# A change to a kernel

A Trainium2 kernel in Tile for eight cores. Each change is traced through the code before it is run; then its result is given, and at the end why.

## The inputs

From the reference program:

~~~python
D_MODEL = 2048
BATCH = 1
SEQ = 512
DEPTH = 1
RW_HEADS = 16
RW_HEAD = 64
RW_DIM = RW_HEADS * RW_HEAD
DECAY_LORA = 96
ICLR_LORA = 96
GATE_LORA = 256
GN_EPS = 64e-5
ATT_HEADS = 16
ATT_KV_HEADS = 4
ATT_GROUP = ATT_HEADS // ATT_KV_HEADS
ATT_HEAD = 64
ATT_Q_DIM = ATT_HEADS * ATT_HEAD
ATT_KV_DIM = ATT_KV_HEADS * ATT_HEAD
WINDOW = 128
BLOCK = 128
D_FF = 5632
CONV_W = 3
RMS_EPS = 1e-6
NEG_BIG = -1e30
RW_SHIFT_COLS = 3 * RW_DIM + DECAY_LORA + ICLR_LORA + GATE_LORA
ATT_COLS = ATT_Q_DIM + 2 * ATT_KV_DIM
GATE_COLS = 2 * D_MODEL
IN_COLS = RW_SHIFT_COLS + ATT_COLS + GATE_COLS
kernel_name = "hybrid_rwkv7_swa_gated_convffn"
_drawn_inputs = setup_float32
def setup_float32(seed: int = 0) -> dict:
    key = jax.random.key(0)
    ks = jax.random.split(key, 26)
    f32 = jnp.float32
    L = DEPTH
    nrm = lambda k, shape, s: jax.random.normal(k, shape, f32) * s
    return {
        "x": nrm(ks[0], (BATCH, SEQ, D_MODEL), 1.0),
        "norm1_g": 1.0 + nrm(ks[1], (L, D_MODEL), 0.02),
        "w_in": nrm(ks[2], (L, D_MODEL, IN_COLS), D_MODEL ** -0.5),
        "rw_mu": jax.random.uniform(ks[3], (L, RW_SHIFT_COLS), f32),
        "rw_w0": jax.random.uniform(ks[4], (L, RW_DIM), f32, -6.0, -1.0),
        "rw_w2": nrm(ks[5], (L, DECAY_LORA, RW_DIM), 0.1 * DECAY_LORA ** -0.5),
        "rw_a0": nrm(ks[6], (L, RW_DIM), 0.5),
        "rw_a2": nrm(ks[7], (L, ICLR_LORA, RW_DIM), ICLR_LORA ** -0.5),
        "rw_g2": nrm(ks[8], (L, GATE_LORA, RW_DIM), GATE_LORA ** -0.5),
        "rw_k_k": 0.85 + nrm(ks[9], (L, RW_DIM), 0.02),
        "rw_k_a": 1.0 + nrm(ks[10], (L, RW_DIM), 0.02),
        "rw_r_k": nrm(ks[11], (L, RW_HEADS, RW_HEAD), 0.1),
        "rw_gn_w": 1.0 + nrm(ks[12], (L, RW_DIM), 0.02),
        "rw_gn_b": nrm(ks[13], (L, RW_DIM), 0.02),
        "q_norm_g": 1.0 + nrm(ks[14], (L, ATT_HEAD), 0.02),
        "k_norm_g": 1.0 + nrm(ks[15], (L, ATT_HEAD), 0.02),
        "attn_sinks": nrm(ks[16], (L, ATT_HEADS), 0.5),
        "w_branch": nrm(ks[17], (L, RW_DIM + ATT_Q_DIM, D_MODEL), RW_DIM ** -0.5),
        "w_out": nrm(ks[18], (L, D_MODEL, D_MODEL), D_MODEL ** -0.5),
        "norm2_g": 1.0 + nrm(ks[19], (L, D_MODEL), 0.02),
        "w_up": nrm(ks[20], (L, D_MODEL, 2 * D_FF), D_MODEL ** -0.5),
        "conv_w": nrm(ks[21], (L, CONV_W, 2 * D_FF), CONV_W ** -0.5),
        "conv_b": nrm(ks[22], (L, 2 * D_FF), 0.02),
        "w_down": nrm(ks[23], (L, D_FF, D_MODEL), D_FF ** -0.5),
    }
def setup_float32(seed=0):
    import zlib
    import numpy as np
    out = dict(_drawn_inputs(seed))
    spreads = {}
    factors = {'norm1_g': 4.031,
     'rw_w2': 64.0,
     'rw_k_k': 200.0,
     'rw_k_a': 8.0,
     'rw_gn_w': 200.0,
     'rw_gn_b': 200.0,
     'q_norm_g': 200.0,
     'k_norm_g': 200.0,
     'attn_sinks': 31.4,
     'norm2_g': 32.272,
     'conv_b': 32.296}
    for name, (base, spread) in spreads.items():
        noise = np.random.default_rng([zlib.crc32(name.encode()), seed]).standard_normal(out[name].shape)
        drawn = base * np.exp(spread * noise) if base else spread * noise
        out[name] = __import__('jax').numpy.asarray(drawn.astype(out[name].dtype))
    for name, factor in factors.items():
        out[name] = (out[name] * factor).astype(out[name].dtype)
    return out
def setup_inputs():
    return {k: jnp.asarray(v).astype(jnp.bfloat16) for k, v in setup_float32(0).items()}
~~~

## The kernel

This version passes the check below. Parts that the changes do not touch are left out, as marked.

~~~python
import itertools
import math
import numpy as np
import ml_dtypes
import concourse.bass as bass
from concourse import mybir
BF = mybir.dt.bfloat16
F32 = mybir.dt.float32
ALU = mybir.AluOpType
ACT = mybir.ActivationFunctionType
AX = mybir.AxisListType
G8 = [list(range(8))]
CORES = ("core_a", "core_b", "hbm")
NEG = -1e30
T = 512
HT = 256
LN_C = -0.5 * math.exp(-0.5)
def input_shard_spec():
    last2 = (None, CORES)
    last3 = (None, None, CORES)
    mid3 = (None, CORES, None)
    return {
        "w_branch": last3, "w_out": last3, "w_down": last3,
        "rw_w0": last2, "rw_a0": last2, "rw_k_k": last2, "rw_k_a": last2,
        "rw_gn_w": last2, "rw_gn_b": last2, "rw_r_k": mid3,
        "rw_w2": last3, "rw_a2": last3, "rw_g2": last3,
        "attn_sinks": last2, "norm2_g": last2,
    }
def _consts():
    p = np.arange(128)
    same = (p[:, None] // 64) == (p[None, :] // 64)
# ... lines 32 to 48 left out
def kernel(tc, ins, outs):
    nc = tc.nc
    V, S, P, TE, SY = nc.vector, nc.scalar, nc.gpsimd, nc.tensor, nc.sync
# ... lines 52 to 64 left out
    ):
# ... lines 66 to 69 left out
        def big(shape, dt, name, kb):
            return bp.tile(list(shape), dt, name=name, tag=name, offset=int(kb * 1024))
        def mmt(shape=(128, 512), dt=F32):
            return pmm.tile(list(shape), dt, tag="mm", name="mmps")
        def rwt(shape=(128, 512), dt=F32):
            return prw.tile(list(shape), dt, tag="rw", name="rwps")
        def att_t(shape=(128, 512), dt=F32):
            return pat.tile(list(shape), dt, tag="at", name="atps")
        cb = kp.tile([128, 898], BF, name="cb")
        ident_t = kp.tile([128, 128], BF, name="ident")
# ... lines 80 to 83 left out
        eyef = kp.tile([128, 128], F32, name="eyef")
        vg = kp.tile([16, 128], BF, name="vg")
        va = kp.tile([7, 128], BF, name="va")
        vn = kp.tile([4, 128], BF, name="vn")
        vm = kp.tile([4, 128], BF, name="vm")
# ... lines 89 to 96 left out
        lw2 = kp.tile([120, 2, 128], BF, name="lw2")
        la2 = kp.tile([120, 3, 128], BF, name="la2")
        lg2 = kp.tile([120, 5, 128], BF, name="lg2")
# ... lines 100 to 103 left out
        alb = kp.tile([128, 2, 256], F32, name="alb")
        snk = kp.tile([128, 2], BF, name="snk")
        xo = kp.tile([128, 4, 256], BF, name="xo")
        vb = kp.tile([44, 128], BF, name="vb")
# ... lines 108 to 122 left out
        def some(n):
            for _ in range(n):
                tiny.pop(0)()
# ... lines 126 to 155 left out
        def load(out, in_):
            d = SY.dma_start(out=out, in_=in_)
            if len(bulk) >= 3:
                tc.add_manual_dep(d.ins, bulk[-3].ins.name,
                                  mybir.DependencyInfo(mybir.DependencyClass.Sync, mybir.DependencyReason.DATA))
            bulk.append(d)
            return d
# ... lines 163 to 180 left out
        vcol = kp.tile([128, 32], F32, name="vcol")
# ... lines 182 to 185 left out
        rmask = kp.tile([128, HT], F32, name="rmask")
# ... lines 187 to 189 left out
        rstd = kp.tile([128, T], F32, name="rstd")
        ssq = kp.tile([128, 4, 2], F32, name="ssq")
        ssm = kp.tile([128, 4], F32, name="ssm")
        junk = big([128, 1024], BF, "junk", 138)
        junk2 = big([128, 1024], BF, "junk2", 106)
        mhalf = kp.tile([128, 8], F32, name="mhalf")
        V.memset(mhalf[:], -0.5)
        half = kp.tile([128, 1], F32, name="half")
        V.memset(half[:], 0.5)
        lnc = kp.tile([128, 1], F32, name="lnc")
        V.memset(lnc[:], LN_C)
        def rsq_bcast(src, n, scale, add, name, alloc=rwt, gap=1.7, pin=None):
            s = kp.tile([128, 8], F32, name="rsq", tag="rsq" + name, bufs=1)
# ... lines 203 to 205 left out
            else:
                V.tensor_scalar(sv, src, scale, add, op0=ALU.mult, op1=ALU.add)
            last["pow" + name] = P.tensor_tensor(sv, sv, mhalf[:, 0:2 * n], op=ALU.pow)
            if n > 1:
                X = kp.tile([128, n // 2, 2, 128], F32, name="rsx", tag="rsx" + name[0], bufs=1)
# ... lines 211 to 229 left out
        def after(op, what):
            tc.add_manual_dep(op.ins, last[what].ins.name, mybir.DependencyInfo(
                mybir.DependencyClass.NoSync, mybir.DependencyReason.SCHED_ONLY))
        def run(g):
            for _ in g:
                pass
        def xsq(t, c, eng):
            xc = xs[:, t, c * 1024:c * 1024 + 1024]
            if eng is V:
                return V.tensor_tensor_reduce(junk2[:], xc, xc, 1.0, 0.0, op0=ALU.mult, op1=ALU.add, accum_out=ssq[:, t, c:c + 1])
            else:
                return S.activation(junk[:], xc, ACT.Square, accum_out=ssq[:, t, c:c + 1])
        def xprep(h):
            for k4 in range(4):
                ps = (rwt if h or k4 > 1 else att_t)((128, 4, HT), BF)
                for kk in range(4):
                    for j in range(2):
# ... lines 247 to 268 left out
        def xprep1():
            pss = [rwt((128, 4, HT), BF) for _ in range(4)]
            for j in range(2):
                js = slice(j * 128, j * 128 + 128)
# ... lines 273 to 287 left out
        def xrstd(h):
            V.tensor_tensor(ssm[:, 2 * h:2 * h + 2], ssq[:, 2 * h:2 * h + 2, 0], ssq[:, 2 * h:2 * h + 2, 1], op=ALU.add)
            (ps,) = yield from rsq_bcast(ssm[:, 2 * h:2 * h + 2], 1, 1.0 / 2048, 1e-6, "x", att_t, 0.0, "mm" if h else "xp")
            op = S.copy(rstd[:, h * HT:(h + 1) * HT], ps)
            if h:
                after(op, "sq")
# ... lines 294 to 298 left out
        vx = kp.tile([128, 12], F32, name="vx")
# ... lines 300 to 303 left out
        V.tensor_copy(vcol[:, 16:20], vps[:])
        V.tensor_scalar(vx[:, 0:4], vcol[:, 16:20], -1.0, 1.0, op0=ALU.mult, op1=ALU.add)
        def vectors():
            vps = rwt((128, 7), BF)
            TE.transpose(vps[:], va[0:7, :], ident[0:7, 0:7])
            V.tensor_copy(vcol[:, 20:27], vps[:])
            V.tensor_scalar(vx[:, 4:6], vcol[:, 20:22], 0.5, None, op0=ALU.mult)
            V.tensor_scalar(vx[:, 6:7], k_a, -1.0, 1.0, op0=ALU.mult, op1=ALU.add)
        def vectors2():
            vps = att_t((128, 4), BF)
            TE.transpose(vps[:], vn[:], ident[0:4, 0:4])
            V.tensor_copy(vcol[:, 27:31], vps[:])
            V.tensor_scalar(vx[:, 7:8], vcol[:, 29:30], 0.125, None, op0=ALU.mult)
        def zmm(w, h, m=128, off=0, mark="z"):
            ps = (att_t if mark == "l1" or w is w_k and h else mmt)((128, HT))
            for k in range(16):
                last[mark] = last["mm"] = TE.matmul(ps[0:m, :], w[:, k, off:off + m], hT[:, k, h * HT:(h + 1) * HT], start=k == 0, stop=k == 15)
                if w is w_r and not h and k == 8 or w is w_k and h and not k:
                    after(last["mm"], "ss")
                if k % 4 == 3 and k < 15:
                    yield 0.53
            return ps
        zlast = kp.tile([128, 5], F32, name="zlast")
        V.memset(zlast[:], 0.0)
        hs = lambda h: slice(h * HT, (h + 1) * HT)
        zshift = {n: [kp.tile([128, HT], F32 if n == "k" else BF, name=f"zs_{n}{h}") for h in range(2)] for n in "rkvl"}
        def zrw(n, w, h, mu, om, m=128):
            ps = yield from zmm(w, h, m)
            zevac(n, ps, h, mu, om)
            yield 0.53
        LR = slice(64, 120)
        def zevac(n, ps, h, mu, om, R=slice(0, 128)):
            z = kp.tile([128, 1 + HT], F32, name="zb", tag="zb", bufs=2)
# ... lines 337 to 339 left out
            t = kp.tile([128, HT], F32, name="zt", tag="zt", bufs=2)
            op = S.activation(t[R, :], z[R, 1:1 + HT], ACT.Copy, scale=om[R])
            if n == "r" and not h:
                after(op, "th")
            last["zs" + n] = V.scalar_tensor_tensor(zshift[n][h][R, :], z[R, 0:HT], mu[R], t[R, :], op0=ALU.mult, op1=ALU.add)
            if n == "l":
                V.tensor_tensor(zshift[n][h][0:64, :], ps[0:64, :], rstd[0:64, hs(h)], op=ALU.mult)
            if not h:
                V.tensor_copy(zlast[R, i:i + 1], z[R, HT:HT + 1])
            done.add((n, h))
        def gather(out, src, pat, stream, **kw):
            with tc.collective(replica_groups=G8, shared_outs=[out], sems=1, stream=stream) as cc:
                (recv,) = cc.sems
                inc = cc.remote_dma_broadcast_einops(out, src, remote_sem=recv, repeat=pat, **kw)
                cc.wait_inc(recv, inc, acquire=[out])
        lall = [big([120, 8, HT], BF, f"lall{h}", 4 * h) for h in range(2)]
        zr, zk, zv = zshift["r"], zshift["k"], zshift["v"]
        done = set()
        zk_g = lambda h: zrw("k", w_k, h, mu_k, om_k)
        zr_g = lambda h: zrw("r", w_r, h, mu_r, om_r)
        zv_g = lambda h: zrw("v", w_v, h, mu_v, om_v)
        def grab(g):
            while True:
                try:
                    next(g)
                except StopIteration as e:
                    return e.value
        xr = xrstd(1)
        def lora(h, mid):
            ps_l = grab(zmm(w_l, h, 120, 0, f"l{h}"))
            mid()
            zevac("l", ps_l, h, mu_l, om_l, LR)
            gather(lall[h][:], zshift["l"][h][0:120, :], "R p f -> S p R f", "l")
        xp1 = xprep1()
        def mid0():
            next(xp1)
            run(xrstd(0))
        lora(0, mid0)
        run(xp1)
        next(xr)
        rp_cm = tc.sbuf_pool(name="rwkv", bufs=1)
        rp = rp_cm.__enter__()
        pb = kp.tile([128, 8, 65], F32, name="pb")
        V.memset(pb[:, :, 0:1], 1.0)
        MQ = kp.tile([128, 8, 2, 128], BF, name="MQ")
        P.memset(MQ[:], 0.0)
        Hs = [None] + [kp.tile([128, 128], BF, name=f"H{c}", tag="H", bufs=3) for c in range(1, 9)]
        omine = [kp.tile([128, 2, HT], BF, name=f"omine{h}") for h in range(2)]
        orw = [big([128, 8, HT], BF, f"orw{h}", 4 * h) for h in range(2)]
        oat = [big([128, 8, HT], BF, f"oat{h}", 8 + 4 * h) for h in range(2)]
        def rf(name, dt=F32, shape=(128, HT), bufs=1):
            return rp.tile(list(shape), dt, name=name, tag=name, bufs=bufs)
        def c4(ap):
            return ap.rearrange("p (c t) -> p c t", t=64)
        gcol = kp.tile([128, 1], F32, name="gcol")
        def rwkv(h):
            la = lall[h]
            def r0(name, dt, kb):
                return rf(name, dt) if h else big([128, HT], dt, name + "_0", kb)
            th = rf("th", BF, (120, 2, HT))
            last["th"] = S.activation(th[:], la[:, 0:2, :], ACT.Tanh)
            k, r, v = zk[h], zr[h], zv[h]
            sq = rf("sq", BF)
            last["sq"] = S.activation(sq[:], k[:], ACT.Square, scale=k_k)
            if not h:
                after(last["sq"], "th")
            yield 1.5
            wa = rwt((128, 2, HT))
            op = TE.matmul(wa[:, 0, :], lw2[:, 0, :], th[:, 0, :], start=True, stop=False)
            if not h:
                after(op, "xt")
            TE.matmul(wa[:, 0, :], lw2[:, 1, :], th[:, 1, :], start=False, stop=True)
            TE.matmul(wa[:, 1, :], la2[:, 0, :], la[:, 1, :], start=True, stop=False)
            TE.matmul(wa[:, 1, :], la2[:, 1, :], la[:, 2, :], start=False, stop=False)
            last["wa"] = TE.matmul(wa[:, 1, :], la2[:, 2, :], la[:, 3, :], start=False, stop=True)
            ss = rwt((128, 2, 2))
            for j in range(2):
                last["ss"] = op = TE.matmul(ss[:, j, :], sq[:, j * 128:(j + 1) * 128], hsel, start=True, stop=True)
                if not h:
                    after(op, "wa")
            sm4 = rf("sm4", F32, (128, 4))
            V.tensor_scalar(sm4[:], ss[:].rearrange("p j d -> p (j d)"), 1e-24, None, op0=ALU.max)
            tw = rf("kb")
            S.activation(tw[:], wa[:, 0, :], ACT.Tanh, scale=0.5, bias=w0h)
            ta = rf("rn")
            S.activation(ta[:], wa[:, 1, :], ACT.Tanh, scale=0.5, bias=a0h)
            lw = rf("lw")
            S.activation(lw[:], tw[:], ACT.Identity, scale=LN_C, bias=lnc[:, 0:1])
            a = rf("a")
            S.activation(a[:], ta[:], ACT.Identity, scale=0.5, bias=half[:, 0:1])
            L = rf("L")
            last["L"] = V.tensor_tensor_scan(L[:], rmask[:], lw[:], 0.0, op0=ALU.mult, op1=ALU.add)
            pbh = pb[:, 4 * h:4 * h + 4, :]
            S.activation(pbh[:, :, 1:65], c4(L[:]), ACT.Exp)
            eN = rf("eN")
            last["eN"] = S.activation(eN[:], L[:], ACT.Exp, scale=-1.0)
            Pc, Pp, Pt = pbh[:, :, 64:65], pbh[:, :, 0:64], pbh[:, :, 1:65]
            (rn,) = yield from rsq_bcast(sm4[:], 2, 1.0, 0.0, "k", rwt, 2.2, "mm")
            while ("r", h) not in done:
                yield 0.5
            kkn = rf("kkn")
            V.scalar_tensor_tensor(kkn[:], k[:], k_k, rn, op0=ALU.mult, op1=ALU.mult)
            AR = big([128, 2, HT], BF, f"AR{h}", 46.5 if h else 105)
            V.scalar_tensor_tensor(c4(AR[:, 0, :]), c4(kkn[:]), -1.0, Pp, op0=ALU.mult, op1=ALU.mult)
            V.tensor_tensor(c4(AR[:, 1, :]), c4(r[:]), Pt, op=ALU.mult)
            kb = rf("kb")
            V.tensor_tensor(kb[:], kkn[:], a[:], op=ALU.mult)
            BK = big([128, 2, HT], F32, f"BK{h}", 108)
            V.tensor_tensor(BK[:, 0, :], kb[:], eN[:], op=ALU.mult)
            af = rf("lw")
            op = P.tensor_scalar(af[:], a[:], k_a, omka, op0=ALU.mult, op1=ALU.add)
            kp_ = rf("L")
            P.tensor_tensor(kp_[:], k[:], af[:], op=ALU.mult)
            V.tensor_tensor(BK[:, 1, :], kp_[:], eN[:], op=ALU.mult)
            BKb = big([128, 2, HT], BF, f"BKb{h}", 140)
            S.copy(BKb[:], BK[:])
            TMc = rf("TMc", BF, (128, 2, HT))
            for i in range(2):
                P.tensor_tensor(c4(TMc[:, i, :]), c4(BK[:, i, :]), Pc.to_broadcast([128, 4, 64]), op=ALU.mult)
            rk = rf("rk", BF)
            P.tensor_tensor(rk[:], r[:], kp_[:], op=ALU.mult)
            while ("v", h) not in done:
                yield 0.5
            sg = big([120, 5, HT], BF, f"sg{h}", 44)
            op = S.activation(sg[:], la[:, 3:8, :], ACT.Tanh, scale=0.5)
            if not h:
                after(op, "eN")
                gcp = rwt((128, 1))
                for i in range(5):
                    TE.matmul(gcp[:], lg2[:, i, :], ones[0:120, 0:1], start=i == 0, stop=i == 4)
                V.tensor_scalar(gcol[:], gcp[:], 0.5, None, op0=ALU.mult)
            gps = rwt((128, HT))
            for i in range(5):
                TE.matmul(gps[:], lg2[:, i, :], sg[:, i, :], start=i == 0, stop=i == 4)
            gt = r0("gt", BF, 89)
            S.activation(gt[:], gps[:], ACT.Identity, scale=0.5, bias=gcol[:])
            yield 4.5 if h else 2.2
            units = [(2 * j + hd, j, hd, c) for j in range(2) for hd in range(2) for c in range(2)]
            sl = lambda i: slice(i * 64, i * 64 + 64)
            tok = lambda j, c: slice(j * 128 + c * 64, j * 128 + c * 64 + 64)
            AT = big([128, 4, 4, 64], BF, f"AT{h}", 136)
            N = [rf("N", BF, (128, 4, 64), bufs=2)] + [None] * 5
            Nt = [None] * 5
            for hd in range(2):
                ps = rwt((128, 2, 4, 64))
                nps = rwt((128, 2, 64))
                for u, j, hh, c in units:
                    if hh != hd:
                        continue
                    ts = tok(j, c)
                    ar = AR[sl(hd), :, ts]
                    TE.matmul(ps[sl(c), j, 0:2, :], BKb[sl(hd), 0, ts], ar, start=True, stop=True)
                    TE.matmul(ps[sl(c), j, 2:4, :], BKb[sl(hd), 1, ts], ar, start=True, stop=True)
                    TE.matmul(nps[sl(c), j, :], AR[sl(hd), 0, ts], BKb[sl(hd), 0, ts], start=True, stop=True)
                op = V.tensor_tensor(AT[:, hd::2, :, :], ps[:], mask4.unsqueeze(1).to_broadcast([128, 2, 4, 64]), op=ALU.mult)
                if not h:
                    after(op, "zsv")
                V.tensor_tensor(N[0][:, hd::2, :], nps[:], masklow.unsqueeze(1).to_broadcast([128, 2, 64]), op=ALU.mult)
                yield 0.5
            Nt[0] = AT[:, :, 0, :]
            St = rf("S", BF, (128, 4, 64), bufs=2)
            V.tensor_tensor(St[:], Nt[0], eyec.unsqueeze(1).to_broadcast([128, 4, 64]), op=ALU.add)
            tmp = rwt((128, 2, 4, 128), BF)
            for j in range(2):
                TE.transpose(tmp[:, j, 0, :], AR[:, 0, j * 128:(j + 1) * 128], ident)
                for i in range(3):
                    src = TMc[:, i, :] if i < 2 else v[:]
                    TE.transpose(tmp[:, j, 1 + i, :], src[:, j * 128:(j + 1) * 128], ident)
            TM = big([128, 2, 4, 128], BF, f"TM{h}", 106)
            S.copy(TM[:], tmp[:])
            yield 0.3
            for lv in range(1, 6):
                p1 = rwt((128, 4, 64))
                for u, j, hd, c in units:
                    TE.matmul(p1[sl(c), u, :], Nt[lv - 1][sl(c), u, :], N[lv - 1][sl(c), u, :], start=True, stop=True)
                N[lv] = rf("N", BF, (128, 4, 64), bufs=2)
                S.copy(N[lv][:], p1[:])
                if lv < 5:
                    p2 = rwt((128, 4, 64))
                    for u, j, hd, c in units:
                        TE.matmul(p2[sl(c), u, :], N[lv - 1][sl(c), u, :], Nt[lv - 1][sl(c), u, :], start=True, stop=True)
                    Nt[lv] = rf("Nt", BF, (128, 4, 64), bufs=2)
                    V.tensor_copy(Nt[lv][:], p2[:])
                yield 0.6
                p3 = rwt((128, 4, 64))
                for u, j, hd, c in units:
                    TE.matmul(p3[sl(c), u, :], N[lv][sl(c), u, :], St[sl(c), u, :], start=True, stop=True)
                S2 = rf("S", BF, (128, 4, 64), bufs=2)
                V.tensor_tensor(S2[:], p3[:], St[:], op=ALU.add)
                St = S2
                if lv == 2:
                    akv_ps = rwt((128, 4, 64))
                    for u, j, hd, c in units:
                        TE.matmul(akv_ps[sl(c), u, :], AT[sl(c), u, 2, :], TM[sl(c), j, 3, sl(hd)], start=True, stop=True)
                    akv = rf("akv", BF, (128, 4, 64))
                    S.copy(akv[:], akv_ps[:])
            yield 0.6
            wz_ps = rwt((128, 4, 2, 64))
            for u, j, hd, c in units:
                TE.matmul(wz_ps[sl(c), u, 0, :], St[sl(c), u, :], TM[sl(c), j, 0, sl(hd)], start=True, stop=True)
                TE.matmul(wz_ps[sl(c), u, 1, :], St[sl(c), u, :], akv[sl(c), u, :], start=True, stop=True)
            WZ = rf("WZ", BF, (128, 4, 2, 64))
            S.copy(WZ[:], wz_ps[:])
            yield 0.8
            for c in range(2):
                rows = slice(c * 64, c * 64 + 64)
                mq = rwt((128, 2, 2, 64))
                for u in range(4):
                    j, hd = u // 2, u % 2
                    o = slice(hd * 64, hd * 64 + 64)
                    TE.matmul(mq[o, j, 0, :], WZ[rows, u, 0, :], TM[rows, j, 1, o], start=True, stop=True)
                    TE.matmul(mq[o, j, 1, :], TM[rows, j, 1, o], WZ[rows, u, 1, :], start=True, stop=False)
                    TE.matmul(mq[o, j, 1, :], TM[rows, j, 2, o], TM[rows, j, 3, o], start=False, stop=True)
                for hd in range(2):
                    o = slice(hd * 64, hd * 64 + 64)
                    dst = MQ[o, 4 * h + c:4 * h + 4:2, :, o]
                    if hd:
                        S.copy(dst, mq[o])
                    else:
                        V.tensor_copy(dst, mq[o])
            Rp = rf("Rp", BF, (128, 2, 128))
            yps = []
            for c in range(2):
                rps = rwt((128, 2, 64))
                for u, j, hd, cc in units:
                    if cc == c:
                        TE.matmul(rps[sl(hd), j, :], WZ[sl(c), u, 0, :], AT[sl(c), u, 1, :], start=True, stop=True)
                V.tensor_tensor(Rp[:, :, sl(c)], rps[:], AR[:, 1, :].rearrange("p (j t) -> p j t", t=128)[:, :, sl(c)], op=ALU.add)
            for c in range(2):
                yps.append(rwt((128, 2, 64)))
                for u, j, hd, cc in units:
                    if cc == c:
                        TE.matmul(yps[c][sl(hd), j, :], WZ[sl(c), u, 1, :], AT[sl(c), u, 1, :], start=j == 0, stop=False, skip_group_check=True)
                        TE.matmul(yps[c][sl(hd), j, :], TM[sl(c), j, 3, sl(hd)], AT[sl(c), u, 3, :], start=False, stop=False, skip_group_check=True)
            bps = rwt((128, HT))
            TE.matmul(bps[:], blk, rk[:], start=True, stop=True)
            bon = r0("bon", F32, 104)
            V.tensor_tensor(bon[:], bps[:], v[:], op=ALU.mult)
            done.add(("st", h))
            yield 0.4
            for c in range(4):
                g = 4 * h + c
                if g == 0:
                    V.tensor_copy(Hs[1][:], MQ[:, 0, 1, :])
                    continue
                TE.matmul(yps[c % 2][:, c // 2, :], Hs[g][:], Rp[:, c // 2, sl(c % 2)], start=False, stop=c // 2 == 1,
                          skip_group_check=True)
                if g < 7:
                    hp = rwt((128, 128))
                    TE.matmul(hp[:], MQ[:, g, 0, :], Hs[g][:], start=True, stop=True)
                    hq = rf("hq", F32, (128, 128), bufs=2)
                    V.scalar_tensor_tensor(hq[:], Hs[g][:], pb[:, g, 64:65], MQ[:, g, 1, :], op0=ALU.mult, op1=ALU.add)
                    V.tensor_tensor(Hs[g + 1][:], hp[:], hq[:], op=ALU.add)
                yield 0.6
            yb = r0("sq", BF, 88)
            for c in range(2):
                S.copy(yb[:].rearrange("p (j c t) -> p j c t", j=2, c=2)[:, :, c, :], yps[c][:])
            yield 0.5
            yd = rwt((128, HT))
            TE.matmul(yd[:], center, yb[:], start=True, stop=True)
            ydf = r0("kb", F32, 102)
            V.tensor_copy(ydf[:], yd[:])
            ysq = r0("rk", BF, 88.5)
            S.activation(ysq[:], yd[:], ACT.Square)
            yield 0.7
            yv = rwt((128, 2, 2))
            for j in range(2):
                TE.matmul(yv[:, j, :], ysq[:, j * 128:(j + 1) * 128], hsel, start=True, stop=True)
            (yr,) = yield from rsq_bcast(yv[:].rearrange("p j d -> p (j d)"), 2, 1.0 / 64, 64e-5, "ky", rwt, 1.7, "mm")
            yn = r0("kkn", F32, 103)
            V.tensor_tensor(yn[:], ydf[:], yr, op=ALU.mult)
            V.scalar_tensor_tensor(yn[:], yn[:], gn_w, bon[:], op0=ALU.mult, op1=ALU.add)
            V.scalar_tensor_tensor(omine[h][:, 0, :], yn[:], gn_b, gt[:], op0=ALU.add, op1=ALU.mult)
            gather(orw[h][:], omine[h][:, 0, :], "R p f -> S p R f", f"o{h}")
        kn = rp.tile([128, T], BF, name="kn")
        vtm = rp.tile([128, 4, 128], BF, name="vtm")
        qn = rp.tile([128, 2, HT], BF, name="qn")
        P.memset(qn[:], 0.0)
        snkf = rp.tile([128, 2], F32, name="snkf")
        V.tensor_copy(snkf[:], snk[:])
        att_in = {}
        kvz = [(rp.tile([128, HT], BF, name=f"kz{h}"), rp.tile([128, HT], BF, name=f"vz{h}")) for h in range(2)]
        for _, vz in kvz:
            P.memset(vz[0:64, :], 0.0)
        def kv_in(h):
            kz, vz = kvz[h]
            for p in (slice(0, 64), slice(64, 128)):
                SY.dma_start(out=kz[p].unsqueeze(1), in_=lall[h][0:64, bass.ds(kvh * 2, 1), :])
            SY.dma_start(out=vz[64:128].unsqueeze(1), in_=lall[h][0:64, bass.ds(kvh * 2 + 1, 1), :])
        def att_z(h):
            ps = yield from zmm(w_q, h)
            qz = rf("qz")
            V.tensor_tensor(qz[:], ps[:], rstd[:, hs(h)], op=ALU.mult)
            sqk = rf("sqk", BF, (128, 2, HT))
            S.activation(sqk[:, 0, :], qz[:], ACT.Square)
            yield 0.53
            kz, vz = kvz[h]
            S.activation(sqk[:, 1, :], kz[:], ACT.Square)
            att_in[h] = qz, kz, vz, sqk
            yield 0.53
        def att(h):
            qz, kz, vz, sqk = att_in[h]
            vp = att_t((128, 2, 2, 64))
            for j in range(2):
                TE.matmul(vp[:, j], vz[:, j * 128:(j + 1) * 128], ident[:, 64:128].unsqueeze(1).to_broadcast([128, 2, 64]),
                          start=True, stop=True)
            S.copy(vtm[:, 2 * h:2 * h + 2, :], vp[:].rearrange("p j a d -> p j (a d)"))
            ms = att_t((128, 2, 2, 2))
            for j in range(2):
                for b in range(2):
                    TE.matmul(ms[:, j, b, :], sqk[:, b, j * 128:(j + 1) * 128], hsel, start=True, stop=True)
            rqk = yield from rsq_bcast(ms[:].rearrange("p j b d -> p (j b d)"), 4, 1.0 / 64, 1e-6, "q", att_t, (0.1, 0.1, 0.1))
            for i, R in enumerate((slice(0, 64), slice(64, 128))):
                V.scalar_tensor_tensor(qn[R, i, :], qz[R, :], qgain[R], rqk[0][R], op0=ALU.mult, op1=ALU.mult)
            V.scalar_tensor_tensor(kn[:, hs(h)], kz[:], kgain, rqk[1], op0=ALU.mult, op1=ALU.mult)
            yield 0.8
            yield 0.0
            mxa = rf("mxa", F32, (128, 2, 2))
            den = rf("den", F32, (128, 4))
            pT = big([128, 4, 2, 128], BF, f"pT{h}", 110)
            pr = big([128, 4, 256], BF, f"pr{h}", 112)
            sc = []
            for hd in range(2):
                ps = att_t((128, 2, 256))
                sc.append(ps)
                for j in range(2):
                    n = 2 * h + j
                    lo = 0 if n else 128
                    TE.matmul(ps[:, j, lo:256], qn[:, hd, j * 128:(j + 1) * 128], kn[:, n * 128 - 128 + lo:(n + 1) * 128],
                              start=True, stop=True)
                for j in range(2):
                    lo = 0 if 2 * h + j else 128
                    V.tensor_tensor_reduce(ps[:, j, lo:], ps[:, j, lo:], alb[:, hd, lo:], 1.0, snkf[:, hd:hd + 1], op0=ALU.add,
                                           op1=ALU.max, accum_out=mxa[:, hd, j:j + 1])
                yield 0.3
            sk = snkf[:].unsqueeze(2).to_broadcast([128, 2, 2])
            nm = rf("nm", F32, (128, 4))
            P.tensor_scalar(nm[:], mxa[:].rearrange("p j d -> p (j d)"), -1.0, None, op0=ALU.mult)
            es = rf("es", F32, (128, 2, 2))
            P.tensor_tensor(es[:], sk, mxa[:], op=ALU.subtract)
            S.activation(es[:], es[:], ACT.Exp)
            for u in range(4):
                hd, j = u // 2, u % 2
                lo = 0 if 2 * h + j else 128
                S.activation(pr[:, u, lo:], sc[hd][:, j, lo:], ACT.Exp, bias=nm[:, u:u + 1], accum_out=den[:, u:u + 1])
            V.tensor_tensor(den[:], den[:], es[:].rearrange("p j d -> p (j d)"), op=ALU.add)
            V.reciprocal(den[:], den[:])
            for u in range(4):
                lo = 0 if 2 * h + u % 2 else 128
                V.tensor_scalar(pr[:, u, lo:], pr[:, u, lo:], den[:, u:u + 1], None, op0=ALU.mult)
            yield 0.3
            yield 0.3
            yield 0.3
            pT_ps = att_t((128, 4, 2, 128), BF)
            for u in range(4):
                for b in range(2):
                    if 2 * h + u % 2 or b:
                        TE.transpose(pT_ps[:, u, b, :], pr[:, u, b * 128:(b + 1) * 128], ident)
            if h:
                S.copy(pT[:], pT_ps[:])
            else:
                S.copy(pT[:, 0::2, 1, :], pT_ps[:, 0::2, 1, :])
                S.copy(pT[:, 1::2], pT_ps[:, 1::2])
            yield 0.5
            op = att_t((128, 2, 2, 128))
            for u in range(4):
                hd, j = u // 2, u % 2
                n = 2 * h + j
                if n:
                    TE.matmul(op[:, hd, j, :], vtm[:, n - 1, :], pT[:, u, 0, :], start=True, stop=False)
                TE.matmul(op[:, hd, j, :], vtm[:, n, :], pT[:, u, 1, :], start=n == 0, stop=True)
            for hd in range(2):
                o = slice(hd * 64, hd * 64 + 64)
                S.copy(omine[h][o, 1, :], op[o, hd].rearrange("p j t -> p (j t)"))
            gather(oat[h][:], omine[h][:, 1, :], "R p f -> S p R f", f"a{h}")
            yield 0.3
        gts = [big([128, 4, HT], BF, f"gts{h}", 40 + 2 * h) for h in range(2)]
        w_g = [big([128, 16, 256], BF, f"w_g{b}", 48 + 8 * b) for b in range(2)]
        def loads_g():
            kv_in(0)
            for g, base in ((0, 5056), (1, 7104)):
                for q in range(2):
                    load(w_g[g][:, 8 * q:8 * q + 8, :], win[:, 8 * q:8 * q + 8, bass.ds(pid * 256 + base, 256)])
            kv_in(1)
            late_loads()
            yield 0.0
        def gates(h, cols):
            for m in cols:
                ps = yield from zmm(w_g[m // 2], h, 128, (m % 2) * 128)
                gz = kp.tile([128, HT], F32, name="gz", tag="zt", bufs=2)
                V.tensor_tensor(gz[:], ps[:], rstd[:, hs(h)], op=ALU.mult)
                S.activation(gz[:], gz[:], ACT.Tanh, scale=0.5)
                S.activation(gts[h][:, m, :], gz[:], ACT.Identity, scale=0.5, bias=half[:, 0:1])
                yield 0.53
        ymine = [big([128, 2, HT], BF, f"ymine{h}", 138 if h else 80) for h in range(2)]
        yall = [big([128, 8, 2, HT], BF, f"yall{h}", 16) for h in range(2)]
        hmine = [big([128, 2, HT], BF, f"hmine{h}", 139 if h else 82) for h in range(2)]
        hall = [big([128, 8, 2, HT], BF, f"hall{h}", 48 + 8 * h) for h in range(2)]
        sqx = [big([128, 2, HT], BF, f"sqx{h}", 140 if h else 81) for h in range(2)]
        x1T = [kp.tile([128, 2, HT], BF, name=f"x1T{h}") for h in range(2)]
        rstd2 = [kp.tile([128, HT], F32, name=f"rstd2_{h}") for h in range(2)]
        def branch(h):
            for m in range(2):
                acc = []
                for b, src in ((1, oat[h]), (0, orw[h])):
                    ps = mmt((128, HT))
                    for k in range(8):
                        last["mm"] = TE.matmul(ps[:], w_b[:, b * 8 + k, m * 128:(m + 1) * 128], src[:, k, :], start=k == 0, stop=k == 7)
                        if k == 3:
                            yield 0.53
                    t = kp.tile([128, HT], F32, name="bt", tag="bt", bufs=2)
                    V.tensor_tensor(t[:], gts[h][:, 2 * b + m, :], ps[:], op=ALU.mult)
                    acc.append(t)
                    if b:
                        yield 0.53
                V.tensor_tensor(ymine[h][:, m, :], acc[0][:], acc[1][:], op=ALU.add)
                if m:
                    gather(yall[h][:], ymine[h][:], "R p a f -> S p R a f", f"o{h}")
                yield 0.53
        ssl = {}
        def outp(h):
            for m in range(2):
                ps = mmt((128, HT))
                for k in range(16):
                    last["mm"] = TE.matmul(ps[:], w_o[:, k, m * 128:(m + 1) * 128], yall[h][:, k // 2, k % 2, :], start=k == 0, stop=k == 15)
                    if k == 0:
                        for j in range(2):
                            TE.matmul(ps[:, j * 128:(j + 1) * 128], xo[:, 2 * h + j, m * 128:(m + 1) * 128], ident,
# ... lines 768 to 780 left out
            sm = kp.tile([128, 2], F32, name="sm", tag="sm", bufs=2)
            V.tensor_copy(sm[:], sp[:])
            ssl[h] = kp.tile([128, 8, 2], F32, name="sall", tag="sall", bufs=2)
            gather(ssl[h][:], sm[:], "R p f -> S p R f", f"s{h}")
            yield 0.1
        def norm2(h):
            ssum = kp.tile([128, 2], F32, name="ssum", tag="ssum", bufs=2)
            last["ssum"] = V.reduce_sum(ssum[:], ssl[h][:].rearrange("p r f -> p f r"), axis=AX.X)
            (ps,) = yield from rsq_bcast(ssum[:], 1, 1.0 / 2048, 1e-6, "x2", att_t, 1.0, "cv0" if not h else "cv10")
            S.copy(rstd2[h][:], ps)
        w_u1 = big([128, 8, 2, 704], BF, "w_u1", 84)
        def loads_u1():
            for q in range(8):
                for g in range(2):
                    load(w_u1[:, q:q + 1, g, :], wup[:, 8 + q:9 + q, bass.ds(pid * 704 + g * 5632, 704)])
            yield 0.0
        def vec2():
            vectors2()
            yield 0.1
        def alt(a, b):
            b = iter(b)
            for c in a:
                yield c
                got = 0.0
                while got < 1.0:
                    d = next(b, None)
                    if d is None:
                        break
                    got += d
                    yield d
            yield from b
        def weave(main, fill):
            debt = 0.0
            for want in main:
                debt += 1.35 * want
                while debt > 0:
                    c = next(fill, None)
                    if c is None:
                        break
                    debt -= c
        def late(f, *args):
            yield from f(*args)
        g0, g_r = rwkv(0), zr_g(0)
        fill = itertools.chain(
            g_r, zk_g(1), loads_g(), zv_g(0), vec2(), att_z(0),
            alt(late(att, 0), itertools.chain(zr_g(1), zv_g(1), gates(0, range(4)))), att_z(1),
            alt(late(att, 1), gates(1, (0, 1))), branch(0), gates(1, (2, 3)), outp(0))
        def first():
            ps_k = grab(zmm(w_k, 0))
            zevac("k", ps_k, 0, mu_k, om_k)
            vectors()
            next(g0)
            next(g_r)
            next(g_r)
            run(xr)
        lora(1, first)
        P.tensor_tensor(blk, blk, r_k.to_broadcast([128, 128]), op=ALU.mult)
        def both():
            g1 = rwkv(1)
            n = 0
            for y in g0:
                if ("st", 0) in done and ("v", 1) in done and n < 5:
                    n += 1
                    y += 0.3 * next(g1)
                yield y
            while ("v", 1) not in done:
                yield 0.5
            run(loads_u1())
            yield from g1
# ... lines 850 to 859 left out
        vcb = fp.tile([128, 44], F32, name="vcb")
        vps2 = rwt((128, 44), BF)
        TE.transpose(vps2[:], vb[:], ident[0:44, 0:44])
        V.tensor_copy(vcb[:], vps2[:])
        def cvec(j, m):
            if m == 10:
                c = 40 + j
            else:
                c = j * 10 + m
            return vcb[:, c:c + 1]
        halo = fp.tile([128, 11, 2], BF, name="halo")
        fmine = [fp.tile([128, 6, HT], BF, name=f"fmine{h}") for h in range(2)]
        fall = [big([128, 8, 5, HT], BF, f"fall{h}", 24 if h else 64) for h in range(2)]
        frem = [big([128, 4, HT], BF, f"frem{h}", 44 if h else 110) for h in range(2)]
        def conv_mm(m, h):
            ps = (mmt if m < 5 else rwt)((128, HT))
            for k in range(16):
                kr, ka = k // 2, k % 2
                rhs = hall[h][:, kr, ka, :]
                if m < 10:
                    last[f"cv{m}"] = TE.matmul(ps[:], w_uk(k)[:, m // 5, (m % 5) * 128:(m % 5 + 1) * 128], rhs, start=k == 0, stop=k == 15)
                else:
                    last["cv10"] = TE.matmul(ps[:], w_mix[:, k, :, :].rearrange("p g c -> p (g c)"), rhs, start=k == 0, stop=k == 15)
            return ps
        def conv(m, h, ps=None):
            ps = ps or conv_mm(m, h)
            u = fp.tile([128, 2 + HT], BF, name="u", tag="u", bufs=6)
# ... lines 887 to 893 left out
            c = fp.tile([128, HT], BF, name="cv", tag="cv", bufs=4)
            c2 = fp.tile([128, HT], F32, name="cv2", tag="cv2", bufs=4)
            S.activation(c2[:], u[:, 2:], ACT.Identity, scale=cvec(2, m), bias=cvec(3, m))
            V.scalar_tensor_tensor(c2[:], u[:, 1:1 + HT], cvec(1, m), c2[:], op0=ALU.mult, op1=ALU.add)
            V.scalar_tensor_tensor(c[:], u[:, 0:HT], cvec(0, m), c2[:], op0=ALU.mult, op1=ALU.add)
            return c
        def up(h, hooks):
            for i in range(6):
                if i < 5:
# ... lines 903 to 908 left out
                    s = fp.tile([128, HT], BF, name="sl", tag="sl", bufs=2)
                    S.activation(s[:], cg[:], ACT.Silu)
                    V.tensor_tensor(fmine[h][:, i, :], s[:], cv[:], op=ALU.mult)
                else:
# ... lines 913 to 919 left out
                    s = fp.tile([128, HT], BF, name="sl", tag="sl", bufs=2)
# ... lines 921 to 938 left out
        for i in range(5):
            d = load(w_d[:, :, i, :], wdr[i * 128:(i + 1) * 128])
            if not i:
                tc.add_manual_dep(d.ins, last["ssum"].ins.name,
# ... lines 943 to 948 left out
        def down(h):
            for j in range(2):
                t = 2 * h + j
                ts = slice(j * 128, (j + 1) * 128)
                ps = rwt((128, 256))
                for a in range(2):
                    m = TE.matmul(ps[:, a * 128:(a + 1) * 128], x1T[h][:, a, ts], ident, start=a == 0, stop=False,
# ... lines 956 to 964 left out
                om = fp.tile([128, 256], BF, name="om", tag="om", bufs=4)
# ... lines 966 to 968 left out
                else:
                    om2 = fp.tile([128, 256], BF, name="om", tag="om", bufs=4)
# ... lines 971 to 981 left out
~~~

## The check

Each version is built for the chip and then run in the instruction-level simulator with its race detector on. The run must end, and the outputs must be finite and agree with the reference within bounds. A version can fail by a data race, a semaphore race, a deadlock, NaN or inf, wrong values, a read of memory that it has not written, or a refusal by the build. The simulator fills memory that was never written with NaN and refuses most reads of bytes that still belong to an earlier tile. Tile gives a tile its slot at its first write; tiles of one tag take their slots in the order in which the code first writes them, while other ready work may be reordered; a deadlock over slots is found when the kernel is built. The race detector takes semaphore waits and drains, with what follows from them, as order. Queue order serves between TensorE's matmuls and transposes, except in the row-tile case below; on another engine it does not order a compute instruction's write after an earlier compute instruction's read, whatever the distance. It also counts as data races, when nothing orders them, two engines on one PSUM bank and 32-partition quadrant, reads included; two matmuls from different row tiles of one tiling mode into one bank and quadrant; and two Pool instructions in which different Q7 cores both read or both write the same 16 partitions, the cores being counted from each operand's start partition. A wait on an engine's compute instruction covers its earlier compute instructions. Most reads of SBUF or PSUM bytes last written under another tensor's name are refused, padding included.

## Change 1, to the kernel above

~~~diff
--- before.py
+++ after.py
@@ -559,12 +559,10 @@
                         V.tensor_copy(dst, mq[o])
             Rp = rf("Rp", BF, (128, 2, 128))
             yps = []
-            for c in range(2):
-                rps = rwt((128, 2, 64))
-                for u, j, hd, cc in units:
-                    if cc == c:
-                        TE.matmul(rps[sl(hd), j, :], WZ[sl(c), u, 0, :], AT[sl(c), u, 1, :], start=True, stop=True)
-                V.tensor_tensor(Rp[:, :, sl(c)], rps[:], AR[:, 1, :].rearrange("p (j t) -> p j t", t=128)[:, :, sl(c)], op=ALU.add)
+            rps = rwt((128, 2, 128))
+            for u, j, hd, c in units:
+                TE.matmul(rps[sl(hd), j, sl(c)], WZ[sl(c), u, 0, :], AT[sl(c), u, 1, :], start=True, stop=True)
+            V.tensor_tensor(Rp[:], rps[:], AR[:, 1, :].rearrange("p (j t) -> p j t", t=128), op=ALU.add)
             for c in range(2):
                 yps.append(rwt((128, 2, 64)))
                 for u, j, hd, cc in units:
~~~

### Trace

1. The diff has one hunk, in `rwkv(h)` between `Rp = rf(...)` and the `yps` loop.
 - Removed: a loop over `c` with one `rwt((128, 2, 64))` tile per `c`, four matmuls each, and a VectorE add into `Rp[:, :, sl(c)]`.
 - Added: one `rps = rwt((128, 2, 128))`, eight matmuls into `rps[sl(hd), j, sl(c)]`, and one VectorE add over the whole of `Rp`.
 - Touched: tag "rw", one PSUM bank in place of two, and reads of `WZ`, `AT` and `AR`. No explicit semaphore is edited.

2. Shapes and values.
 - `rps` holds 2·128 fp32 = 1024 bytes per partition, inside a 2 KiB bank.
 - `AR[:, 1, :]` has HT = 256 columns, and `t=128` gives (128, 2, 128), matching `Rp` and `rps`.
 - Old column addressing was `[:, :, sl(c)]`, which for each j starts at flat column j·128 + c·64. The new target [j, c·64 : c·64+64] names the same columns.
 - All eight matmuls together cover hd 0/1 × j 0/1 × c 0/1, so every byte the add reads has been written under the name `rps`.
 - The numbers intended are unchanged.

3. Operand legality. The add takes one PSUM input and one SBUF input and writes bf16 to SBUF, which VectorE may do. Each matmul has K = 64, M = 64 and N = 64, starting at partition 0 or 64. This closes.

4. Does the new loop damage names? `for u, j, hd, c in units` rebinds `c`, but the next loop is `for c in range(2)`, which resets it. `units` itself is not changed. Closed.

5. Does `start=True` on eight matmuls in one bank lose a sum? Each is a complete group with `stop=True`, and nothing accumulates on them later. Clearing written-bits leaves data alone, so no value is lost this way.

6. Slots and removed waits. One "rw" tile fewer is first written, and it is released after a single add. The waits that leave are those of the second `rps` tile on its slot and of the second add on its matmuls. The single add must still wait for all eight matmuls, and the `yps` matmuls that read `Rp` wait for the add. No cycle appears in the printed lines.

7. Which array tiles write the single bank? `units` is ordered j, hd, c:
 - trip 0: (0, 0, 0, 0), operands `WZ[0:64]`, `AT[0:64]`, row tile 0, output partitions 0–63, columns 0–63 of j = 0;
 - trip 1: (0, 0, 0, 1), operands at partitions 64–127, row tile 64, output partitions 0–63, columns 64–127 of j = 0;
 - trip 4: (2, 1, 0, 0), row tile 0, output partitions 64–127, j = 1;
 - trip 7: (3, 1, 1, 1), row tile 64, output partitions 64–127, j = 1.
 Trips 0 and 1 use one 64×64 mode, different row tiles, the same bank and the same quadrants 0 and 1.

8. Is anything between trips 0 and 1 an order? They are neighbours on TensorE. Their inputs `WZ` and `AT` were finished before, and neither reads the other's output. Their columns are disjoint. The Trainium skill states that matmuls of different row tiles may run at the same time, that they may not access one PSUM bank together, and that software must synchronise them; it reports the collision error, or silently wrong sums, for one bank and quadrant. Tile gives two TensorE instructions queue order only, and that is not enough across row tiles of one tiling mode. No wait stands between the two.

9. Did the old block have the same pairing? There, `if cc == c` confined each `rps` to one row tile. Its two column tiles (hd = 0 and 1) went to different quadrants. Two live tiles do not share a bank, so row tiles 0 and 64 never met.

10. Do neighbouring blocks give the same separation? The `AT` block uses one `ps` and one `nps` per hd, its row tile. `mq` and the tile-local `yps` writes are one tile per c. `p1`, `p2`, `p3`, `akv_ps` and `wz_ps` write `sl(c)` from rows `sl(c)`, hence different quadrants. The merged `rps` is the only place that mixes them.

11. Weighing: data, shapes, slots and accumulation bits all close. The pairs of trips (0,1), (2,3), (4,5) and (6,7) each put two row tiles into one bank and quadrant with queue order alone, first in `rwkv(0)`, on any schedule. The forecast is a PSUM data race reported there, before any value is compared.

Verdict before the run: it fails with a data race (chance of passing: 4 in 100).

### Result

The version failed with a data race.

~~~text
concourse.bass_interp.WorkerRaceCondition: Worker process crashed during simulation: 1 (exit code 1), 2 (exit code 1), 3 (exit code 1), 4 (exit code 1), 5 (exit code 1), 6 (exit code 1), 7 (exit code 1), 8 (exit code 1)
Worker 1 raised bass_rust.PsumBankConflict: PSUM bank conflict (core 0): PE WRITE(rwps_1050) and the earlier PE WRITE(rwps_1050) both use PSUM bank 5, partitions 0-31, and nothing orders them: the earlier instruction is PE instruction #916 and engine PE is only synchronized with PE instructions through #854. PSUM collision: two Tensor Engine matmuls from different row tiles (stationary operands at SBUF partitions 0 and 64, tiling mode 64x64) write the same PSUM bank quadrant (partitions 0-63 and 0-63) without ordering. The PE array runs different row tiles of one tiling mode concurrently; on t [cut]
Prior Instruction I-1051 :  PE Matmult out=[dt.float32@rwps_1050_set:[[256, 64], [1, 64]]] in=[dt.bfloat16@AT0_688_set+64:[[1024, 64], [1, 64]], dt.bfloat16@WZ_1005_set:[[512, 64], [1, 64]]] start_tensor_calc=True stop_tensor_calc=True tile_size=(64, 64) tile_position=(0, 0) ldweights=False  layer=timed_kernel
Current Instruction I-1052 :  PE Matmult out=[dt.float32@rwps_1050_set+64:[[256, 64], [1, 64]]] in=[dt.bfloat16@AT0_688_set+65600:[[1024, 64], [1, 64]], dt.bfloat16@WZ_1005_set+32768:[[512, 64], [1, 64]]] start_tensor_calc=True stop_tensor_calc=True tile_size=(64, 64) tile_position=(64, 0) ldweights=False  layer=timed_kernel
Prior Instruction Traceback:
File "kernel.py", line 848, in kernel
weave(both(), fill)
File "kernel.py", line 812, in weave
for want in main:
File "kernel.py", line 839, in both
for y in g0:
File "kernel.py", line 564, in rwkv
TE.matmul(rps[sl(hd), j, sl
~~~

## Trying a fix

Steps 7 and 8 found it: I-1051 and I-1052 are trips 0 and 1, from row tiles 0 and 64, both into `rwps_1050` in bank 5, partitions 0-63. The repair keeps the single `rps` and has VectorE's read of one half stand between the row tiles.

~~~diff
--- before.py
+++ after.py
@@ -561,7 +561,9 @@
             yps = []
             rps = rwt((128, 2, 128))
-            for u, j, hd, c in units:
-                TE.matmul(rps[sl(hd), j, sl(c)], WZ[sl(c), u, 0, :], AT[sl(c), u, 1, :], start=True, stop=True)
-            V.tensor_tensor(Rp[:], rps[:], AR[:, 1, :].rearrange("p (j t) -> p j t", t=128), op=ALU.add)
+            for c in range(2):
+                for u, j, hd, cc in units:
+                    if cc == c:
+                        TE.matmul(rps[sl(hd), j, sl(c)], WZ[sl(c), u, 0, :], AT[sl(c), u, 1, :], start=True, stop=True)
+                V.tensor_tensor(Rp[:, :, sl(c)], rps[:, :, sl(c)], AR[:, 1, :].rearrange("p (j t) -> p j t", t=128)[:, :, sl(c)], op=ALU.add)
             for c in range(2):
                 yps.append(rwt((128, 2, 64)))
~~~

The first add waits for the four matmuls of row tile 0. Tile orders two engines on one bank within a tensor, so row tile 64's first matmul waits for that add, although the columns are disjoint. Each add reads written columns, and clearing written-bits keeps data. The tile count stays at one `rps`, with one add more than the change had. The risk is a bank dependence that is tracked by bytes only, which would leave the same conflict. Chance of passing: 88 in 100.

The patched version passed the check.

The pass bears out the forecast: the bank dependence holds although the columns are disjoint, and its risk did not come true. The patch cures the fault in the simulator; it was not run on a chip. It keeps the single `rps` and gives up the single VectorE add. Unlike the kernel before the change, it makes the second four matmuls wait for the first add, because both use one bank. The printed lines show no other place to mend.

## Why change 1 failed

The rule that decides is that matmuls of different row tiles of one tiling mode may not access one PSUM bank and quadrant together, and that queue order does not separate them. The Trainium skill, on PSUM, and the check's own terms both say so. Before the change, one `rps` per `c`, filtered by `if cc == c`, kept each bank to one row tile, whose two hd halves write different quadrants.

On a chip: the skill reports error 1004 at four or more fp32 columns per matmul for such a pair, and these write 64.

The trace in hindsight. The forecast was right, and steps 7 and 8 decided it. One entry of step 7 is false: trip 4 is (2, 1, 0, 0) with hd = 0, so `sl(hd)` puts its output on partitions 0–63, not 64–127. The forecast does not turn on it, because the pair (4,5) still puts two row tiles into one bank and quadrant.

The failing run met the collision at the first pair; the pairs (2,3), (4,5) and (6,7) were not reached in it. Step 6's view that the slots form no cycle fits a build that ended without a deadlock. The patched version ran to the end with the same single `rps`, with a VectorE add between the two row tiles.

To carry over. When PSUM tiles filled by matmuls from operands at different start partitions are merged into one, list each matmul's row tile and output quadrants; disjoint columns do not separate two row tiles in one bank and quadrant.
